# A change to a kernel

A Trainium2 kernel in Tile. Each change is traced through the code before it is run; then its result is given, and at the end why.

## The inputs

From the reference program:

~~~python
D_MODEL = 1024
BATCH = 1
SEQ = 1024
DEPTH = 1
CHUNK = 64
Q_BLOCK = 128
MIX = D_MODEL
W_LRU = MIX // 2
LRU_BLOCKS = 8
LRU_BW = W_LRU // LRU_BLOCKS
LRU_C = 8.0
CONV_A = 4
SB_HEADS = 4
SB_DH = MIX // 4 // SB_HEADS
SB_W = SB_HEADS * SB_DH
DF_HEADS = 4
DF_DV = MIX // 4 // DF_HEADS
DF_DQK = DF_DV // 2
DF_W = DF_HEADS * DF_DV
D_FF = ((8 * D_MODEL // 3 + 255) // 256) * 256
CONV_FF = 3
EPS = 1e-6
IN_SIZES = [W_LRU, W_LRU, SB_W, SB_W, SB_W, DF_W, DF_W, DF_W]
P_IN = sum(IN_SIZES)
kernel_name = 'hybrid_rglru_stickbreak_diffattn_convffn'
_drawn_inputs = setup_inputs
def setup_inputs(seed: int = 0) -> dict:
    key = jax.random.key(seed)
    ks = jax.random.split(key, 24)
    f32 = jnp.float32
    def nrm(k, shape, fan_in):
        return jax.random.normal(k, shape, f32) * (fan_in ** -0.5)
    def gain(k, shape):
        return 1.0 + 0.02 * jax.random.normal(k, shape, f32)
    def small(k, shape):
        return 0.01 * jax.random.normal(k, shape, f32)
    a_c = jax.random.uniform(ks[8], (DEPTH, W_LRU), f32, minval=0.9, maxval=0.999)
    a_base = a_c ** (1.0 / LRU_C)
    return {
        'x': jax.random.normal(ks[0], (BATCH, SEQ, D_MODEL), f32),
        'norm1_g': gain(ks[1], (DEPTH, D_MODEL)),
        'w_in': nrm(ks[2], (DEPTH, D_MODEL, P_IN), D_MODEL),
        'conv_a_w': nrm(ks[3], (DEPTH, CONV_A, W_LRU), CONV_A),
        'conv_a_b': small(ks[4], (DEPTH, W_LRU)),
        'w_rgate': nrm(ks[5], (DEPTH, LRU_BLOCKS, LRU_BW, LRU_BW), LRU_BW),
        'b_rgate': small(ks[6], (DEPTH, W_LRU)),
        'w_igate': nrm(ks[7], (DEPTH, LRU_BLOCKS, LRU_BW, LRU_BW), LRU_BW),
        'b_igate': small(ks[9], (DEPTH, W_LRU)),
        'lru_lambda': jnp.log(a_base) - jnp.log1p(-a_base),
        'lam_q1': 0.1 * jax.random.normal(ks[10], (DEPTH, DF_DQK), f32),
        'lam_k1': 0.1 * jax.random.normal(ks[11], (DEPTH, DF_DQK), f32),
        'lam_q2': 0.1 * jax.random.normal(ks[12], (DEPTH, DF_DQK), f32),
        'lam_k2': 0.1 * jax.random.normal(ks[13], (DEPTH, DF_DQK), f32),
        'subln_g': gain(ks[14], (DEPTH, DF_DV)),
        'w_out': nrm(ks[15], (DEPTH, MIX, D_MODEL), MIX),
        'norm2_g': gain(ks[16], (DEPTH, D_MODEL)),
        'w_ff_up': nrm(ks[17], (DEPTH, D_MODEL, 2 * D_FF), D_MODEL),
        'conv_ff_w': nrm(ks[18], (DEPTH, CONV_FF, 2 * D_FF), CONV_FF),
        'conv_ff_b': small(ks[19], (DEPTH, 2 * D_FF)),
        'w_ff_down': nrm(ks[20], (DEPTH, D_FF, D_MODEL), D_FF),
        'final_g': gain(ks[21], (D_MODEL,)),
    }
def setup_inputs(seed=0):
    import zlib
    import numpy as np
    out = dict(_drawn_inputs(seed))
    spreads = {}
    factors = {'norm1_g': 2.986,
     'b_rgate': 31.432,
     'b_igate': 30.299,
     'lam_q2': 200.0,
     'subln_g': 26.122,
     'norm2_g': 4.36,
     'conv_ff_b': 23.028,
     'final_g': 20.753,
     'conv_a_b': 3.01}
    for name, (base, spread) in spreads.items():
        noise = np.random.default_rng([zlib.crc32(name.encode()), seed]).standard_normal(out[name].shape)
        drawn = base * np.exp(spread * noise) if base else spread * noise
        out[name] = __import__('jax').numpy.asarray(drawn.astype(out[name].dtype))
    for name, factor in factors.items():
        out[name] = (out[name] * factor).astype(out[name].dtype)
    return out
~~~

## The kernel

This version passes the check below. Parts that the changes do not touch are left out, as marked.

~~~python
from contextlib import ExitStack
import concourse.bass as bass
import concourse.tile as tile
from concourse import bass_utils, mybir
from concourse.masks import make_identity
from concourse._compat import with_exitstack
F32 = mybir.dt.float32
F32R = mybir.dt.float32r
I32 = mybir.dt.int32
AF = mybir.ActivationFunctionType
ALU = mybir.AluOpType
PSUM = bass.MemoryType.PSUM
DRAM = bass.MemoryType.DRAM
P = 128
S = 1024
D = 1024
KT = D // P
HALF = 512
EPS = 1e-6
D_FF = 2816
NF = D_FF // P
LRU_C = 8.0
DF_SCALE = 32.0 ** -0.5
SB_SCALE = 64.0 ** -0.5
SLOPES = [2.0 ** (-2.0 * (h + 1)) for h in range(4)]
BIG = 1.0e30
LAM_INIT = 0.8 - 0.6 * 1.0
RSQRT_SEED = 0x5F3759DF
WARM = 14
WARM_T = 4
START = "n0 n1 t0 n2 t1 n3 t2 s1 t3 n4 s2 n5 t4 n6 t5 n7 s3 t6 t7".split()
VECTOR_HI = range(3, 23)
QUOTA = [5.0] * 32 + [4.0] * 16 + [4.8] * 10 + [0.0] * 6
CHORES = (1, 1, 2, 2, 2, 2, 2, 2)
P_COPY = "AAAAAAAA"
REST = (0, 1, 1, 1, 1, 9, 0, 0)
@with_exitstack
def hybrid_trunk(ctx: ExitStack, tc: tile.TileContext, x, norm1_g, w_in, conv_a_w, conv_a_b,
# ... lines 39 to 42 left out
    class Ordered:
        def __init__(self, engine):
            self.engine, self.before = engine, None
        def __getattr__(self, name):
            emit = getattr(self.engine, name)
            def call(*args, **kw):
                ins = emit(*args, **kw)
                if in_order[0]:
                    if self.before is not None:
                        tc.add_manual_dep(ins.ins, self.before.name,
                                          mybir.DependencyInfo(mybir.DependencyClass.NoSync,
                                                               mybir.DependencyReason.DATA),
                                          reason="written order")
                    self.before = ins.ins
                return ins
            return call
    V, A, T = Ordered(nc.vector), Ordered(nc.scalar), Ordered(nc.tensor)
    G = nc.gpsimd
    const = ctx.enter_context(tc.tile_pool(name="const", bufs=1))
    small = ctx.enter_context(tc.tile_pool(name="small", bufs=4))
    big = ctx.enter_context(tc.tile_pool(name="big", bufs=6))
    wst = ctx.enter_context(tc.tile_pool(name="wst", bufs=2))
    dram = ctx.enter_context(tc.tile_pool(name="dram", bufs=1, space=DRAM))
    ps2 = ctx.enter_context(tc.tile_pool(name="ps2", bufs=2, space=PSUM))
    bc = ExitStack()
    ps1 = bc.enter_context(tc.tile_pool(name="ps1", bufs=1, space=PSUM))
    table_use = [None]
    def act(*args, **kw):
        ins = A.activation(*args, **kw)
        if table_use[0] is not None:
            tc.add_manual_dep(ins.ins, table_use[0].name,
                              mybir.DependencyInfo(mybir.DependencyClass.NoSync, mybir.DependencyReason.DATA),
                              reason="table order")
        table_use[0] = ins.ins
    def b16(name, shape=(P, 8, HALF), dt=F32R):
        return big.tile(list(shape), dt, tag="b16", name=name)
    def two_banks(name):
        return ps2.tile([P, S], F32, tag="two", name=name)
    def bank_t(name):
        return ps1.tile([P, HALF], F32, tag="tp", name=name, bufs=3)
# ... lines 83 to 89 left out
    def add_cols(name, w2d, c0, dst=None):
        job_no[name] = len(jobs)
        jobs.append((name, w2d[:, c0:c0 + P].rearrange("(k p) c -> p k c", p=P), True, dst))
    def add_row(name, w2d, k, dst=None):
        job_no[name] = len(jobs)
        jobs.append((name, w2d[k * P:(k + 1) * P, :], False, dst))
    def load_to(n):
        while dma_done[0] < min(n, len(jobs)):
            name, src, cols, _ = jobs[dma_done[0]]
            shape = [P, 8, P] if cols else [P, D]
            if name in direct:
                raw = keep_dst["raw"](name)
            else:
                raw = wst.tile(shape, F32, tag="wraw", name=f"raw_{name}")
            nc.sync.dma_start(raw, src)
            raws[dma_done[0]] = raw
            dma_done[0] += 1
    def split_to(n):
        load_to(n)
        while split_done[0] < min(n, len(jobs)):
# ... lines 110 to 112 left out
            if dst is None:
                hi = wst.tile(shape, F32R, tag="whi", name=f"hi_{name}")
                lo = wst.tile(shape, F32R, tag="wlo", name=f"lo_{name}")
# ... lines 116 to 125 left out
    def weights(name):
        n = job_no[name]
        split_to(n + 1)
        load_to(n + 2)
        return parts.pop(name)
    def ahead(name, more=1):
        n = job_no[name]
        split_to(n + 1 + more)
        load_to(n + 3)
    FT = {}
# ... lines 136 to 143 left out
    def third():
        w = b16("third", (P, 2, 8, P))
        return w[:, 0], w[:, 1]
    for nm in first + later:
        add_cols(nm, w_in[0], FT[nm], third if nm == first[2] else None)
    STREAM = [6, 0, 1, 7, 4]
    KEEP = [2, 5, 3]
# ... lines 151 to 160 left out
    NH = NF // 2
    FO = [f for i in range(NH) for f in (i, i + NH)]
    ident = const.tile([P, P], F32, name="ident")
    make_identity(nc, ident)
    zero = const.tile([P, P], F32, name="zero")
    bones = const.tile([P, 2], F32, name="bones")
    pcol = const.tile([P, 32], F32, name="pcol")
    fcol = const.tile([P, 4 * 44], F32, name="fcol")
    gsub = const.tile([P, 1], F32, name="gsub")
    nlam = const.tile([P, 1], F32, name="nlam")
    spc = const.tile([P, 8], F32, name="spc")
    dfs = const.tile([P, 2], F32, name="dfs")
    eps = const.tile([P, 1], F32, name="eps")
    G.memset(eps, EPS)
    warm = const.tile([P, 1], F32, name="warm")
# ... lines 176 to 188 left out
    def rsqrt_start(xt, junk, scale):
        ss = small.tile([P, 1], F32, tag="ss", name="ss")
        A.activation(junk, xt, AF.Square, accum_out=ss)
        v = small.tile([P, 1], F32, tag="rv", name="rv")
        y = small.tile([P, 1], F32, tag="ry", name="ry")
        A.activation(y, ss, AF.Sqrt, scale=scale, bias=eps)
        V.tensor_scalar(v, ss, scale, EPS, ALU.mult, ALU.add)
        return v, y
    def rsqrt_end(v, y):
        q = small.tile([P, 1], F32, tag="rq", name="rq")
        V.reciprocal(y, y)
        V.scalar_tensor_tensor(q, y, y, v, ALU.mult, ALU.mult)
        V.tensor_scalar(q, q, -0.5, 1.5, ALU.mult, ALU.add)
        V.tensor_tensor(y, y, q, ALU.mult)
        return y
    def rsqrt_bits(ss, n, scale):
        v = small.tile([P, n], F32, tag="bv", name="bv", bufs=2)
        y = small.tile([P, n], F32, tag="by", name="by", bufs=2)
        q = small.tile([P, n], F32, tag="bq", name="bq", bufs=2)
# ... lines 208 to 216 left out
    def transpose_split(xg, hh, hl, t):
        q = (t % 4) * P
        for j in range(2):
            ps = bank_t(f"tp_{t}_{j}").rearrange("p (a b) -> p a b", a=4)
            for k in range(4):
                T.transpose(out=ps[:, k, :], in_=xg[:, (4 * j + k) * P:(4 * j + k + 1) * P], identity=ident)
            h = hh[:, 4 * j:4 * j + 4, q:q + P]
            A.copy(h, ps)
            V.tensor_tensor(hl[:, 4 * j:4 * j + 4, q:q + P], ps, h, ALU.subtract)
# ... lines 226 to 228 left out
    rec = rec_stack.enter_context(tc.tile_pool(name="rec", bufs=1))
    att = att_stack.enter_context(tc.tile_pool(name="att", bufs=1, side="right"))
    def at4(name):
        return att.tile([P, S + 8], F32, tag="at", name=name, bufs=7)
    def lr(name):
        return rec.tile([P, S + 8], F32, tag="lr", name=name, bufs=5)
    def c2(name, dt=F32R):
        return att.tile([P, HALF], dt, tag="c2", name=name, bufs=6)
    wm = ps1.tile([P, P], F32, tag="av", name="warm")
    for _ in range(WARM):
        T.matmul(wm[:, 0:P], lhsT=zero, rhs=zero, start=True, stop=True)
    gb1 = rec.tile([P, S], F32, tag="o", name="gb1", bufs=2)
    xts = []
    for t in range(8):
        if t < 4:
            xt = lr(f"x1_{t}")[:, 0:D]
        else:
            xt = att.tile([P, D], F32, tag="vt", name=f"x1_{t}", bufs=3) if t < 7 else at4(f"x1_{t}")[:, 0:D]
# ... lines 247 to 256 left out
    def mm3(ps, hi, lo, k, h, cs):
        T.matmul(ps, lhsT=hi[:, k, :], rhs=hTh[h][:, k, cs], start=(k == 0), stop=False)
        T.matmul(ps, lhsT=hi[:, k, :], rhs=hTl[h][:, k, cs], start=False, stop=False)
        T.matmul(ps, lhsT=lo[:, k, :], rhs=hTh[h][:, k, cs], start=False, stop=(k == KT - 1))
# ... lines 261 to 309 left out
    def setup_tab():
        tabi = at4("tabi")[:, 0:S].bitcast(I32)
        G.iota(tabi, pattern=[[-1, S]], base=896, channel_multiplier=1)
        V.tensor_copy(tab, tabi)
        V.scalar_tensor_tensor(tab, tab, -1.0, tab, ALU.mult, ALU.max)
        G.memset(tab[0:64, S - 64:S], BIG)
    qk = {}
    def keep_qk(key, scale):
        kind, slot, p = key[0], {"q": 0, "k": 2}[key[1]], int(key[2])
        def consume(h, ps):
            if (kind, p) not in qk:
                qk[kind, p] = b16(f"qk_{kind}{p}", (P, 4, S))
            cs = slice(h * HALF, (h + 1) * HALF)
            hi, lo = qk[kind, p][:, slot, cs], qk[kind, p][:, slot + 1, cs]
            if scale is None:
                A.copy(hi, ps)
                V.tensor_tensor(lo, ps, hi, ALU.subtract)
            else:
                A.activation(hi, ps, AF.Identity, scale=scale)
                V.scalar_tensor_tensor(lo, ps, scale, hi, ALU.mult, ALU.subtract)
        return consume
    vts = {}
    def values(key):
        def consume(h, ps):
            if h == 0:
                vts[key] = att.tile([P, 8, 2, 64], F32, tag="vt", name=f"v_{key}", bufs=3)
            sf = c2(f"vf_{key}_{h}", F32)
            A.copy(sf, ps)
            tp = bank_t(f"vp_{key}_{h}")
            for tb in range(4):
                T.transpose(out=tp[:, tb * P:(tb + 1) * P], in_=sf[:, tb * P:(tb + 1) * P], identity=ident)
            A.copy(vts[key][:, 4 * h:4 * h + 4, :, :], tp.rearrange("p (a b c) -> p a b c", a=4, b=2))
        return consume
# ... lines 343 to 345 left out
    def chore(n=1):
        for _ in range(n):
            if not chores:
                return
            if next(chores[0], "end") == "end":
                chores.pop(0)
# ... lines 352 to 367 left out
    def branch_y(c):
        def consume(h, ps):
            if h == 0:
                lru[c]["ya"] = lr(f"ya_{c}")
            A.copy(lru[c]["ya"][:, h * HALF:(h + 1) * HALF], ps)
            if h == 1:
                (chores if c < 3 else last_scan).append(recur_scan(c))
        return consume
    def recur_gates(c):
# ... lines 377 to 385 left out
        for nm in ("r", "i"):
            raw = st["w" + nm]
            gh = att.tile([P, P], F32R, tag="gw", name=f"gh{nm}_{c}", bufs=4)
            gl = att.tile([P, P], F32R, tag="gw", name=f"gl{nm}_{c}", bufs=4)
# ... lines 390 to 414 left out
        act(a, r, AF.Exp, scale=spc[:, c:c + 1])
        act(th, r, AF.Tanh, scale=spc[:, 4 + c:5 + c])
# ... lines 417 to 438 left out
    def store_mixed(kt, o, name, heads_apart=False):
        md = dram.tile([2, P, S], F32, name=f"m_{kt}")
# ... lines 441 to 466 left out
    def project(name):
        hi, lo = weights(name)
        for h in range(2):
            ps = bank_t(f"pj_{name}_{h}")
            for k in range(KT):
                mm3(ps, hi, lo, k, h, slice(0, HALF))
                if h == 0 and k == 5:
                    ahead(name)
                if k == KT - 1:
                    consumers[name](h, ps)
                yield
    def start_three(names, between):
        w = [parts.pop(nm) for nm in names]
        ps = [two_banks(f"pj_{nm}") for nm in names[:2]]
        for h in range(2):
            for i, nm in enumerate(names):
                bank = ps[i][:, h * HALF:(h + 1) * HALF] if i < 2 else bank_t(f"pj_{nm}_{h}")
                for k in range(KT):
                    mm3(bank, *w[i], k, h, slice(0, HALF))
                consumers[nm](h, bank)
                for fn in between.get((h, i), ()):
                    fn()
    done = set(first)
    def all_projections():
        for nm in later:
            yield from project(nm)
            done.add(nm)
    filler = all_projections()
    fed = [0]
    def fill_to(n):
        while fed[0] < n:
            fed[0] += 1
            next(filler, None)
    def need(*names):
        while not all(n in done for n in names):
            fed[0] += 1
            if next(filler, "end") == "end":
                return
# ... lines 505 to 522 left out
    def scores(kind, p, i, outs_, rows):
        W = P * (i + 1)
        t = qk[kind, p]
        for c0 in range(0, W, 512):
            n = max(256, min(512, W - c0))
            for m, (a, b) in enumerate(((0, 2), (0, 3), (1, 2))):
                for ps, r in outs_:
                    T.matmul(ps[:, c0:c0 + n], lhsT=t[r:r + rows, a, i * P:(i + 1) * P],
                             rhs=t[r:r + rows, b, c0:c0 + n], start=(m == 0), stop=(m == 2))
    sums = {}
    second = {}
    def part_a(kind, h, i, n):
        W = P * (i + 1)
        p, hh = h // 2, h % 2
        if kind == "d":
            mn = small.tile([P, 2], F32, tag="mn", name=f"mn_{h}_{i}")
            if (h % 2, i) == (0, 0):
                sums[h // 2] = small.tile([P, 16], F32, tag="s1", name=f"s1_{h // 2}", bufs=2)
            s1 = sums[h // 2][:, 8 * (h % 2) + i:8 * (h % 2) + i + 1]
            s2 = small.tile([P, 1], F32, tag="s2", name=f"s2_{h}_{i}")
# ... lines 543 to 571 left out
        held[n] = (gam, bet)
        yield
    def part_b(kind, h, i, held):
        W = P * (i + 1)
# ... lines 576 to 586 left out
    def weighted(ptiles, vt, hh, j, put, name, nh):
        av = ps1.tile([P, P], F32, tag="av", name=f"av_{name}")
        held = []
        def gather(c, pt):
            for b in (2, 3, 0, 1):
                kb, qi = 1 - b // 2, b % 2
                if c == j and b == 0:
                    continue
                T.matmul(av[64 * qi:64 * qi + 64, :], lhsT=vt[:, 2 * c + kb, hh, :], rhs=pt[:, b * P:(b + 1) * P],
                         start=(c == 0 and kb == 0), stop=(c == j and kb == qi))
# ... lines 597 to 617 left out
    def put_split(o, hh, j):
        def put(av):
            A.copy(o[:, 512 * hh + P * j:512 * hh + P * j + P], av)
        return put
    def put_plain(o, hh, j):
        def put(av):
            for qi in range(2):
                c0 = P * (2 * j + qi)
                (V.tensor_copy if (hh, j) == (1, 2) else A.copy)(o[64 * hh:64 * hh + 64, c0:c0 + P], av[64 * qi:64 * qi + 64, :])
        return put
    def sub_norm(p, o):
# ... lines 629 to 632 left out
        ss = bank_t(f"ssq_{p}")
# ... lines 634 to 638 left out
        m2 = small.tile([P, 16], F32, tag="m2", name=f"m2_{p}", bufs=2)
# ... lines 640 to 659 left out
    tiles = [("d", h, i) for h in range(4) for i in range(8)]
# ... lines 661 to 665 left out
    def load_mixed():
        for g in range(4):
            mixed[g] = b16(f"mx{g}", (P, 8, 2, 256))
        for g in range(4):
            for kt in STREAM + KEEP[:-2]:
                if kt in mix_dram:
                    load_mixed_tile(g, kt)
                elif g == 0:
                    late.append(kt)
    def load_mixed_tile(g, kt):
        cs = slice(g * 256, (g + 1) * 256)
        nc.sync.dma_start(mixed[g][:, kt].bitcast(F32), mix_dram[kt][:, :, cs].rearrange("a p s -> p a s"))
# ... lines 678 to 692 left out
    held = {}
# ... lines 694 to 696 left out
    def drain(gen):
        for _ in gen:
            pass
    def tile_a(n):
        if n >= len(tiles):
            return
        kind, h, i = tiles[n]
        yield from part_a(kind, h, i, n)
    quota = 0.0
    drain(tile_a(0))
    for n, (kind, h, i) in enumerate(tiles):
# ... lines 708 to 738 left out
        for at, pc_ in enumerate(sched):
# ... lines 740 to 746 left out
        if i % 2 == 1:
# ... lines 748 to 751 left out
            if outs[kind, p] is None:
                outs[kind, p] = rec.tile([P, S], F32, tag="o", name=f"o_{kind}{p}", bufs=2)
# ... lines 754 to 766 left out
    acc = []
    ff = ctx.enter_context(tc.tile_pool(name="ff", bufs=1, side="right"))
    def x4(name, shape=(P, 8, P), dt=F32R):
        return ff.tile(list(shape), dt, tag="x4", name=name, bufs=6)
    def sc(name, shape=(P, 8, P), dt=F32):
        return ff.tile(list(shape), dt, tag="sc", name=name, bufs=2)
    def cv_t(name):
        return ff.tile([P, S], F32, tag="cv", name=name, bufs=2)
    def w2_t(i, name, shape=(P, D), dt=F32):
        return ff.tile(list(shape), dt, tag=f"w2{i}", name=name)
    def snap(tag, name, n=HALF):
        return ff.tile([P, n], F32, tag=tag, name=name)
    keep_dst["f"] = lambda kt: (x4(f"kh_{kt}", (P, D)), x4(f"kl_{kt}", (P, D)))
    keep_dst["raw"] = lambda name: cv_t(f"raw_{name}")
    gb2 = w2_t(0, "gb2")
    cfw = conv_ff_w.rearrange("a b (r p) -> (a b r) p", p=P)
    cfb = conv_ff_b.rearrange("a (r p) -> (a r) p", p=P)
    frows = [snap(tg, f"frow{j}", P)[0:88, :] for j, tg in enumerate(("sa", "sb"))]
    def load_ff():
        nc.sync.dma_start(gb2, norm2_g.broadcast_to([P, D]))
        nc.sync.dma_start(frows[0], cfw[0:88])
        nc.sync.dma_start(frows[1][0:44], cfw[88:132])
        nc.sync.dma_start(frows[1][44:88], cfb)
    def setup_ff():
        for j in range(2):
            pf = bank_t(f"pf{j}")
            T.transpose(out=pf[:, 0:88], in_=frows[j], identity=ident[0:88, 0:88])
            V.tensor_copy(fcol[:, 88 * j:88 * j + 88], pf[:, 0:88])
    x2_dram = dram.tile([4, P, D], F32, name="x2_dram")
    qdram = [dram.tile([7, 2, P, HALF], F32, name=f"qd_{i}") for i in range((NH + 1) // 2)]
    hns = {}
    B = {}
    started = {}
    def norm2_a(t, ps):
        V.tensor_tensor(acc[t], acc[t], ps, ALU.add)
        started[t] = rsqrt_start(acc[t], ps, 1.0 / D)
    def norm2_b(t):
        r = rsqrt_end(*started.pop(t))
        xg = cv_t(f"xg2_{t}")
        V.scalar_tensor_tensor(xg, acc[t], r, gb2, ALU.mult, ALU.mult)
        hns[t] = xg
        if t < 4:
            nc.sync.dma_start(x2_dram[t], acc[t])
    def norm2(t, ps):
        norm2_a(t, ps)
        norm2_b(t)
    def quarter(name):
        return b16(name, (P, 2, 4, HALF))
    def norm2_t(t):
        if t == 0:
            B["h"], B["l"] = b16("h2h"), b16("h2l")
        transpose_split(hns.pop(t), B["h"], B["l"], t)
    def banks_of(t):
        xg = hns.pop(t)
        res = []
        for j in range(2):
            ps = bank_t(f"tp_{t}_{j}").rearrange("p (a b) -> p a b", a=4)
            for k in range(4):
                T.transpose(out=ps[:, k, :], in_=xg[:, (4 * j + k) * P:(4 * j + k + 1) * P], identity=ident)
            res.append(ps)
        return res
    t12, t3f = {}, {}
    def sub(o, a, b):
        V.tensor_tensor(o, a, b, ALU.subtract)
    def tq(t):
        return slice((t % 4) * P, (t % 4 + 1) * P)
    def halves4(tile_):
        return tile_[:, 0], tile_[:, 1]
    def last_tokens(t, beside=None):
        q = tq(t)
        if t == 4:
            B["T1"], B["22"], B["T2"] = quarter("T1"), quarter("B22"), quarter("T2")
            B["T4"] = fin.tile([P, 2, 4, HALF], F32R, tag="acc03", name="T4")
        if t == 5:
            t12[t] = (t12[4][0], snap("sb", "t2f_5").rearrange("p (a b) -> p a b", a=4))
        else:
            t12[t] = halves4(x4(f"t12_{t}", (P, 2, 4, P), F32) if t == 7 else sc(f"t12_{t}", (P, 2, 4, P)))
        if t % 2 == 0:
            t3f[t], t3f[t + 1] = halves4(sc(f"t3f_{t}", (P, 2, 4, P)) if t == 4
                                         else x4(f"t3f_{t}", (P, 2, 4, P), F32))
        t1f, t2f = t12[t]
        b22, t1, t2 = B["22"], B["T1"], B["T2"]
        ps0, ps1 = banks_of(t)
        sub(t1f, ps0, B["h"][:, 0:4, q])
        A.copy(t3f[t], ps0)
        if t == 7:
            c22 = snap("sb", "c22").rearrange("p (a b) -> p a b", a=4)
            A.copy(c22, ps1)
        sub(t1f, t1f, B["l"][:, 0:4, q])
        if t < 7:
            c22 = ps1
            A.copy(b22[:, 0, :, q], c22)
        sub(t2f, ps1, t1f)
        A.copy(t1[:, 0, :, q], t1f)
        A.copy(t2[:, 0, :, q], t2f)
        def rest():
            sub(t3f[t], c22, t3f[t])
            sub(b22[:, 1, :, q], c22, b22[:, 0, :, q])
        if t < 7:
            rest()
        sub(t1[:, 1, :, q], t1f, t1[:, 0, :, q])
        sub(t2[:, 1, :, q], t2f, t2[:, 0, :, q])
        if t == 7:
            A.copy(b22[:, 0, :, q], c22)
            rest()
    def t3_parts(t):
        if t == 4:
            B["T3"] = quarter("T3")
        q, t3 = tq(t), B["T3"]
        A.copy(t3[:, 0, :, q], t3f[t])
        sub(t3[:, 1, :, q], t3f[t], t3[:, 0, :, q])
    def t4_sum(t, eng):
        q, f = tq(t), t12[t][1]
        eng.tensor_tensor(f, f, B["h"][:, 4:8, q], ALU.subtract)
        eng.tensor_tensor(f, f, B["l"][:, 4:8, q], ALU.subtract)
    def t4_parts(t, eng):
        q, t4, f = tq(t), B["T4"], t12[t][1]
        A.copy(t4[:, 0, :, q], f)
        eng.tensor_tensor(t4[:, 1, :, q], f, t4[:, 0, :, q], ALU.subtract)
    rg, rv, wx, wy, wz, ww = {}, {}, {}, {}, {}, {}
    def load_cols(n, which, tile_):
        c0 = (FO[n] + (NF if which == "v" else 0)) * P
        nc.sync.dma_start(tile_, w_ff_up[0, :, c0:c0 + P].rearrange("(k p) c -> p k c", p=P))
        (rv if which == "v" else rg)[n] = tile_
    def raw_t(name):
        return wst.tile([P, 8, P], F32, tag="wraw", name=name)
    def load_pair(n):
        if n < NF:
            load_cols(n, "g", raw_t(f"rg_{n}"))
            load_cols(n, "v", sc(f"rv_{n}"))
    def split(hi, lo, raw):
        A.copy(hi, raw)
        sub(lo, raw, hi)
    def prep_x(n, part="hl"):
        if "h" in part:
            if n < 2:
                hi = wst.tile([P, 8, P], F32R, tag="whi", name=f"xh_{n}")
                lo = wst.tile([P, 8, P], F32R, tag="wlo", name=f"xl_{n}")
            else:
                hi, lo = x4(f"xh_{n}"), x4(f"xl_{n}")
            wx[n] = (hi, lo)
            A.copy(hi, rg[n])
        if "l" in part:
            sub(wx[n][1], rg[n], wx[n][0])
    def prep_w(n, part="hl"):
        if "h" in part:
            w = w2_t((n + 1) % 2, f"w_{n}", (P, 2, 4, P), F32R)
            ww[n] = (w[:, 0], w[:, 1])
            A.copy(w[:, 0], rv[n][:, 4:8])
        if "l" in part:
            sub(ww[n][1], rv[n][:, 4:8], ww[n][0])
    def prep_s(n, part="yz"):
        g, v = rg[n], rv[n]
        if "y" in part:
            V.tensor_tensor(v[:, 4:8], v[:, 0:4], v[:, 4:8], ALU.add)
            sub(v[:, 0:4], g[:, 0:4], v[:, 0:4])
        if "z" in part:
            sub(g[:, 0:4], v[:, 4:8], g[:, 0:4])
            sub(g[:, 4:8], g[:, 4:8], g[:, 0:4])
    def prep_yz(name, n):
        hi, lo = x4(f"{name}h_{n}"), x4(f"{name}l_{n}")
        one, two = (rv[n][:, 4:8], rg[n][:, 0:4]) if name == "y" else (rv[n][:, 0:4], rg[n][:, 4:8])
        A.copy(hi[:, 0:4], one)
        A.copy(hi[:, 4:8], two)
        sub(lo[:, 0:4], one, hi[:, 0:4])
        sub(lo[:, 4:8], two, hi[:, 4:8])
        (wy if name == "y" else wz)[n] = (hi, lo)
    def product(ps, w, k0, b, begin, skip=False, ks=range(4)):
        hi, lo = w
        bh, bl = b
        for k in ks:
            T.matmul(ps, lhsT=hi[:, k0 + k, :], rhs=bh(k), start=(begin and k == 0), stop=False,
                     skip_group_check=skip)
            T.matmul(ps, lhsT=hi[:, k0 + k, :], rhs=bl(k), start=False, stop=False, skip_group_check=skip)
            T.matmul(ps, lhsT=lo[:, k0 + k, :], rhs=bh(k), start=False, stop=(k == 3), skip_group_check=skip)
    def b_(name):
        if name in ("11", "21"):
            k0 = 0 if name == "11" else 4
            return (lambda k: B["h"][:, k0 + k, :]), (lambda k: B["l"][:, k0 + k, :])
        return (lambda k: B[name][:, 0, k, :]), (lambda k: B[name][:, 1, k, :])
    H0, H1 = slice(0, HALF), slice(HALF, S)
    ad, be, p1, u2, cg, cvl, ga, va = {}, {}, {}, {}, {}, {}, {}, {}
    def prod1(n, ks=range(4)):
        if n not in ad:
            ad[n] = two_banks(f"ad_{n}")
        product(ad[n][:, H0], wx[n], 0, b_("11"), True, ks=ks)
    def copy1(n):
        if n >= 2:
            A.copy(ad[n][:, H1], ad[n][:, H0])
            return
        p1[n] = snap("sa", f"p1_{n}")
        A.copy(p1[n], ad[n][:, H0])
    def prod2(n):
        product(ad[n][:, H1], wx.pop(n), 4, b_("21"), n < 2, n >= 2)
    def c11(n):
        cg[n] = wst.tile([P, S], F32, tag="whi", name=f"cg_{n}")
        if n >= 2:
            A.copy(cg[n][:, H0], ad.pop(n)[:, H1])
        else:
            V.tensor_tensor(cg[n][:, H0], p1.pop(n), ad[n][:, H1], ALU.add)
    def tap0(name, c, f):
        cv = cv_t(name)
        A.activation(cv, c, AF.Identity, bias=ffb(f), scale=ffw(2, f))
        return cv
    def taps(cv, c, f):
        for k in (1, 0):
            d = 2 - k
            V.scalar_tensor_tensor(cv[:, d:], c[:, 0:S - d], ffw(k, f), cv[:, d:], ALU.mult, ALU.add)
    def gate_tap0(n):
        if n >= 0:
            ga[n] = tap0(f"ga_{n}", cg[n], FO[n])
    def gate_taps(n):
        if n >= 0:
            taps(ga[n], cg.pop(n), FO[n])
    def val_taps(n):
        if n >= 0:
            taps(va[n], cvl.pop(n), NF + FO[n])
    def silu(n):
        if n >= 0:
            A.activation(ga[n], ga[n], AF.Silu)
    gt = {}
    QN = ("11", "S1", "S2", "S4", "S3", "12", "22")
    def quart(name, i, n=1):
        if n == 1:
            return qdram[i // 2][QN.index(name), i % 2]
        return qdram[i // 2][QN.index(name)].rearrange("f p s -> p f s")
    def s3_sum(i):
        if i >= 0:
            g0 = gt[2 * i]
            sub(g0[:, H1], g0[:, H0], g0[:, H1])
            nc.sync.dma_start(quart("S3", i), g0[:, H1])
    def s_sums(i):
        if i >= 0:
            g0, g1 = gt.pop(2 * i), gt.pop(2 * i + 1)
            sub(g1[:, H1], g1[:, H1], g0[:, H1])
            nc.sync.dma_start(quart("S2", i), g1[:, H1])
            V.tensor_tensor(g0[:, H0], g0[:, H0], g1[:, H1], ALU.add)
            nc.sync.dma_start(quart("S1", i), g0[:, H0])
            sub(g1[:, H0], g1[:, H0], g1[:, H1])
            nc.sync.dma_start(quart("S4", i), g1[:, H0])
    def gated(n):
        if n >= 0:
            i = n // 2
            g = wst.tile([P, S], F32, tag="wlo" if n % 2 else "whi", name=f"g_{n}")
            V.tensor_tensor(g, va.pop(n), ga.pop(n), ALU.mult)
            gt[n] = g
            if n % 2 == 0:
                nc.sync.dma_start(quart("11", i), g[:, H0])
            else:
                nc.sync.dma_start(quart("12", i), g[:, H0])
                nc.sync.dma_start(quart("22", i), g[:, H1])
    def bank_s(i, name):
        return psd.tile([P, HALF], F32, tag=f"s{(i + 3) % 4}", name=name, bufs=1)
    u3, pb, pe = {}, {}, {}
    def prod5(n):
        pb[n] = bank_s(2 * n, f"b_{n}")
        product(pb[n], wy[n], 0, b_("T1"), True)
    def prod6(n):
        product(ad[n][:, H0], wy.pop(n), 4, b_("T2"), False, True)
    def prod4(n):
        pe[n] = bank_s(2 * n + 1, f"e_{n}")
        product(pe[n], ww.pop(n), 0, b_("T4"), True)
    def prod7(n):
        product(ad[n][:, H0], wz[n], 0, b_("T3"), False, True)
    def prod3(n):
        product(pb[n], wz[n], 4, b_("22"), False, True)
        if n < NF - 1:
            wz.pop(n)
    def copy2(n):
        u2[n] = snap("sb", f"u2_{n}")
        A.copy(u2[n], ad[n][:, H0])
    def copy3(n):
        u3[n] = snap("sa", f"u3_{n}")
        A.copy(u3[n], ad[n][:, H0])
    def c22_c21(n, beside=lambda: None, behind=lambda: None):
        cvl[n] = wst.tile([P, S], F32, tag="wlo", name=f"cv_{n}")
        va[n] = cv_t(f"va_{n}")
        V.tensor_tensor(cvl[n][:, H1], u3[n], u5 if n == NF - 1 else pb[n], ALU.add)
        beside()
        V.tensor_tensor(cvl[n][:, H0], u3.pop(n), pe.pop(n), ALU.subtract)
        for h in (H1, H0):
            A.activation(va[n][:, h], cvl[n][:, h], AF.Identity, bias=ffb(NF + FO[n]), scale=ffw(2, NF + FO[n]))
        behind()
    def c12(n):
        V.tensor_tensor(cg[n][:, H1], u2.pop(n), pb[n], ALU.add)
    u5 = None
    def frame(n, nxt):
        nonlocal u5
        if n >= 2:
            prod1(n)
        if n > 2:
            c11(n - 1)
        if n > 0:
            c22_c21(n - 1, lambda: prep_w(n + 1, "h") if 0 < n < NF - 1 else None,
                    lambda: prep_w(n + 1, "l") if 0 < n < NF - 1 else None)
            if n % 2 == 0:
                s3_sum(n // 2 - 1)
            val_taps(n - 1)
        if n >= 2:
            copy1(n)
        if n == 1:
            prod5(n)
        if n > 0:
            prod3(n - 1)
            c12(n - 1)
            prep_yz("z", n)
        load_pair(n + 2)
        if n > 0:
            gate_tap0(n - 1)
        if n >= 2:
            prod2(n)
        nxt(0)
        if n > 0:
            gate_taps(n - 1)
        if n != 1:
            prod5(n)
        nxt(1)
        if n % 2 == 1:
            s_sums((n - 3) // 2)
        if n == NF - 1:
            u5 = x4("u5", (P, HALF), F32)
            A.copy(u5, pb[n])
        prod6(n)
        copy2(n)
        if n > 0:
            silu(n - 1)
        nxt(2)
        if n == NF - 1:
            prod3(n)
        prod4(n)
        if n > 0:
            gated(n - 1)
        nxt(3)
        prod7(n)
        copy3(n)
    def operands(n):
        def step(i):
            if i == 0:
                if n >= 2:
                    prep_x(n, "h")
                if n < 2:
                    prep_w(n, "h")
            elif i == 1:
                if n >= 2:
                    prep_x(n, "l")
                if n < 2:
                    prep_w(n, "l")
                prep_s(n)
            else:
                prep_yz("y", n)
        return step
    def out_mm(ps, t, kt, hi, lo, begin, end):
        m = mixed[t // 2][:, kt]
        tsl = slice((t % 2) * P, (t % 2 + 1) * P)
        for n in range(2):
            ns = slice(n * HALF, (n + 1) * HALF)
            T.matmul(ps[:, ns], lhsT=m[:, 0, tsl], rhs=hi[:, ns], start=begin, stop=False)
            T.matmul(ps[:, ns], lhsT=m[:, 0, tsl], rhs=lo[:, ns], start=False, stop=False)
            T.matmul(ps[:, ns], lhsT=m[:, 1, tsl], rhs=hi[:, ns], start=False, stop=end)
    NS = len(STREAM)
    for grp in range(4):
        toks = (2 * grp, 2 * grp + 1)
        pss = {t: two_banks(f"oc_{t}") for t in toks}
        for ki, kt in enumerate(STREAM + (KEEP if grp == 0 else [])):
            nm = f"wo{grp}_{kt}"
            hi, lo = weights(nm)
            ahead(nm)
            if kt in KEEP:
                kept[kt] = (hi, lo)
            for t in toks:
                out_mm(pss[t], t, kt, hi, lo, ki == 0, ki == 7)
            if grp == 0:
                chore(REST[ki])
                if ki == 7:
                    rec_stack.close()
                    fin = ctx.enter_context(tc.tile_pool(name="fin", bufs=1))
                    acc03 = fin.tile([P, 4, D], F32, tag="acc03", name="acc03")
                    acc += [acc03[:, t, :] for t in range(4)]
                    acc += [fin.tile([P, D], F32, name=f"acc_{t}") for t in range(4, 8)]
            if ki == (7 if grp == 0 else 1):
                for t in toks:
                    nc.sync.dma_start(acc[t], x[0, t * P:(t + 1) * P, :])
                if grp == 0:
                    load_ff()
            if ki == 2 and grp == 1:
                setup_ff()
            if ki == 3 and grp in (1, 2):
                for t in (2 * grp - 2, 2 * grp - 1):
                    norm2_t(t)
            if grp == 3:
                if ki == 1:
                    in_order[0] = True
                    load_cols(1, "g", w2_t(1, "rg_1a"))
                    last_tokens(4)
                    t4_sum(4, V)
                if ki == 2:
                    load_cols(0, "g", raw_t("rg_0"))
                    load_cols(0, "v", raw_t("rv_0"))
                    ahead(f"wo3_{STREAM[3]}")
                    last_tokens(5)
                    t4_sum(5, V)
                if ki == 4:
                    t4_parts(4, V)
                    prep_x(1)
                    prep_x(0)
                    t4_parts(5, V)
        if grp == 0:
            for t in toks:
                norm2(t, pss[t])
            continue
        for t in toks:
            for i, kt in enumerate(KEEP):
                out_mm(pss[t], t, kt, *kept[kt], False, i == len(KEEP) - 1)
            if grp == 3 and t == 6:
                norm2_a(t, pss[t])
                prep_w(0)
                norm2_b(t)
            elif grp == 3:
                norm2_a(t, pss[t])
            else:
                norm2(t, pss[t])
    prod1(0, range(2))
    prep_s(0, "y")
    norm2_b(7)
    last_tokens(6)
    prep_s(0, "z")
    prod1(0, range(2, 4))
    prod2(0)
    prep_yz("y", 0)
    last_tokens(7)
    prod1(1)
    copy1(0)
    prod2(1)
    c11(0)
    copy1(1)
    for t in (6, 7):
        t4_sum(t, V)
        t4_parts(t, V)
    prep_yz("z", 0)
    load_pair(1)
    for t in range(4, 8):
        t3_parts(t)
    c11(1)
    bc.close()
    psd = ctx.enter_context(tc.tile_pool(name="psd", bufs=1, space=PSUM))
    for i in range(4):
        psd.tile([P, HALF], F32, tag=f"s{i}", name=f"s{i}", bufs=1)
    for n in range(NF - 1):
        frame(n, operands(n + 1))
    dw = {}
    PRODS = (("11", "a"), ("S1", "b"), ("S2", "b"), ("S4", "c"), ("S3", "a"), ("12", "d"), ("22", "d"))
    STEPS = [(k, j) for k in range(7) for j in range(6)]
    def dw_at(which, j):
        f = 2 * j + (0 if which in "ab" else 12)
        if f // 4 not in dw:
            dw[f // 4] = b16(f"dw_{f // 4}", (P, 4, D), F32)
        cols = H0 if which in "ad" else H1
        return dw[f // 4][:, f % 4:f % 4 + (1 if j == 5 else 2), cols]
    def load_b(which, j):
        r0 = (2 * j + (0 if which in "ab" else NH)) * P
        n = 1 if j == 5 else 2
        nc.sync.dma_start(dw_at(which, j), w_ff_down[0, r0:r0 + n * P, H0 if which in "ad" else H1]
                          .rearrange("(f p) s -> p f s", p=P))
    LOAD_B = [("a", j) for j in range(6)] + [("b", j) for j in range(6)] + [("c", j) for j in range(6)]
# ... lines 1231 to 1234 left out
    A_TAGS = ["wraw", "wraw"]
    def load_b_to(n):
        while b_done[0] < min(n, len(LOAD_B)):
            load_b(*LOAD_B[b_done[0]])
            b_done[0] += 1
    def load_a_to(n):
        while a_done[0] < min(n, len(STEPS)):
# ... lines 1242 to 1244 left out
            if j == 5:
                araw[s_] = wst.tile([P, 1, HALF], F32, tag=tag, name=f"ar_{s_}")
                nc.sync.dma_start(araw[s_][:, 0], quart(PRODS[k][0], 2 * j))
            else:
                sh = (P, 2, HALF)
                araw[s_] = w2_t(1, "ar_3", sh) if s_ == 3 else wst.tile(list(sh), F32, tag=tag, name=f"ar_{s_}")
# ... lines 1251 to 1253 left out
    def b_tiles(s_):
        sh = (P, 2, HALF)
        if s_ == 0:
            return sc("bh_0", sh, F32R), w2_t(1, "bl_0", sh, F32R)
        if s_ == 1:
            return sc("bh_1", sh, F32R), w2_t(0, "bl_1", sh, F32R)
        turn = (s_ - s_ // 6 - 2) % 3
        if turn == 1:
            return sc(f"bh_{s_}", sh, F32R), sc(f"bl_{s_}", sh, F32R)
        pool, tag = (wst, "wraw") if turn == 0 else (ff, "cv")
        return tuple(pool.tile(list(sh), F32R, tag=tag, name=f"b{c}_{s_}", bufs=2) for c in "hl")
    def prep(s_, part="ab"):
# ... lines 1266 to 1287 left out
        if "b" in part:
            raw = dw_at(which, j)
            if j == 5:
                hi, lo = (ff.tile([P, 1, HALF], F32R, tag=tag, name=f"b_{s_}{tag}") for tag in ("sa", "sb"))
# ... lines 1292 to 1299 left out
    def bank_of(k, t):
        if k in (1, 3, 5):
            if not pv:
                pv.extend((two_banks("v_0"), two_banks("v_1")))
            return pv[t // 2][:, (t % 2) * HALF:(t % 2 + 1) * HALF]
        if t not in pu:
            pu[t] = psd.tile([P, HALF], F32, tag=f"s{(3, 0, 1, 2)[t]}", name=f"u_{t}", bufs=1)
        return pu[t]
# ... lines 1308 to 1310 left out
        ts_ = slice(t * P, (t + 1) * P)
        ps = bank_of(k, t)
# ... lines 1313 to 1320 left out
    def step_mm(s_):
        for t in range(4):
            down_mm(s_, t)
    def add_to(t, cs, ps, op=ALU.add):
        V.tensor_tensor(acc[t][:, cs], acc[t][:, cs], ps, op)
    GOES = ([(0, H0)], [(4, H1)], [(0, H1)], [(0, H1)], [(4, H0), (4, H1)], [(0, H0)])
    todo = []
    def flush(k):
        for t in range(4):
            for t0, cs in GOES[k]:
                todo.append(lambda t=t, t0=t0, cs=cs: add_to(t0 + t, cs, bank_of(k, t)))
            if k in (3, 4):
                todo.append(lambda t=t: right_half(GOES[k][0][0] + t))
            if k == 5:
                todo.append(lambda t=t: left_a(t))
                if t > 0:
                    todo.append(lambda t=t: left_b(t - 1))
        if k == 5:
            todo.append(lambda: left_b(3))
    def o_view(t):
        i = 12 + 2 * t if t < 4 else 2 * (t - 4)
        return dw[i // 4][:, i % 4:i % 4 + 2, H1 if t < 4 else H0]
    ssr, left = {}, {}
    def right_half(t):
        ssr[t] = small.tile([P, 1], F32, tag="sr", name=f"sr_{t}", bufs=8)
        o = o_view(t)[:, 1]
        A.activation(o, acc[t][:, H1], AF.Square, accum_out=ssr[t])
        V.tensor_scalar(ssr[t], ssr[t], 1.0 / D, EPS, ALU.mult, ALU.add)
        V.tensor_tensor(o, acc[t][:, H1], gfin[:, H1], ALU.mult)
    def left_a(t):
        sl = small.tile([P, 1], F32, tag="sl", name=f"sl_{t}")
        v = small.tile([P, 1], F32, tag="rv", name="rv")
        y = small.tile([P, 1], F32, tag="ry", name="ry")
        A.activation(o_view(t)[:, 0], acc[t][:, H0], AF.Square, accum_out=sl)
        A.activation(y, sl, AF.Sqrt, scale=1.0 / D, bias=ssr[t])
        left[t] = (sl, v, y)
    def left_b(t):
        o = o_view(t)
        sl, v, y = left.pop(t)
        V.tensor_scalar(v, sl, 1.0 / D, ssr[t], ALU.mult, ALU.add)
        r = rsqrt_end(v, y)
        A.activation(o[:, 1], o[:, 1], AF.Identity, scale=r)
        V.scalar_tensor_tensor(o[:, 0], acc[t][:, H0], r, gfin[:, H0], ALU.mult, ALU.mult)
        nc.sync.dma_start(out[0, t * P:(t + 1) * P, H1], o[:, 1])
        nc.sync.dma_start(out[0, t * P:(t + 1) * P, H0], o[:, 0])
    def final_left(t):
        add_to(t, H0, bank_of(6, t - 4), ALU.subtract)
        left_a(t)
        left_b(t)
    last = NF - 1
    def start_down(i):
        if i == 0:
            load_a_to(1)
            load_b_to(1)
            load_a_to(2)
            load_b_to(4)
        elif i == 2:
            prep(0, "a")
        elif i == 3:
            prep(0, "b")
            prep(1, "a")
    frame(last, start_down)
    acc03 = fin.tile([P, 4, D], F32, tag="acc03", name="acc03b")
    for t in range(4):
        acc[t] = acc03[:, t, :]
# ... lines 1386 to 1427 left out
_INS = ['x', 'norm1_g', 'w_in', 'conv_a_w', 'conv_a_b', 'w_rgate', 'b_rgate', 'w_igate', 'b_igate',
        'lru_lambda', 'lam_q1', 'lam_k1', 'lam_q2', 'lam_k2', 'subln_g', 'w_out', 'norm2_g',
        'w_ff_up', 'conv_ff_w', 'conv_ff_b', 'w_ff_down', 'final_g']
_OUTS = [((1, 1024, 1024), 'float32')]
def kernel(**inputs):
# ... lines 1433 to 1439 left out
    for name in _INS:
        a = _np.ascontiguousarray(inputs[name])
        arrays[f"in_{name}_dram"] = a
        args.append(nc.dram_tensor(f"in_{name}_dram", a.shape, _mybir.dt.from_np(a.dtype), kind="ExternalInput").ap())
    for i, (shape, dtype) in enumerate(_OUTS):
        dt = _mybir.dt.from_np(_np.dtype(dtype))
        args.append(nc.dram_tensor(f"out_{i}_dram", shape, dt, kind="ExternalOutput").ap())
# ... lines 1447 to 1451 left out
~~~

## The check

Each version is built for the chip and then run in the instruction-level simulator with its race detector on. The run must end, and the outputs must be finite and agree with the reference within bounds. A version can fail by a data race, a semaphore race, a deadlock, NaN or inf, wrong values, a read of memory that it has not written, or a refusal by the build. The simulator fills memory that was never written with NaN and refuses most reads of bytes that still belong to an earlier tile. Tile gives a tile its slot at its first write; tiles of one tag take their slots in the order in which the code first writes them, while other ready work may be reordered; a deadlock over slots is found when the kernel is built. The race detector takes semaphore waits and drains, with what follows from them, as order. Queue order serves between TensorE's matmuls and transposes, except in the row-tile case below; on another engine it does not order a compute instruction's write after an earlier compute instruction's read, whatever the distance. It also counts as data races, when nothing orders them, two engines on one PSUM bank and 32-partition quadrant, reads included; two matmuls from different row tiles of one tiling mode into one bank and quadrant; and two Pool instructions in which different Q7 cores both read or both write the same 16 partitions, the cores being counted from each operand's start partition. A wait on an engine's compute instruction covers its earlier compute instructions. Most reads of SBUF or PSUM bytes last written under another tensor's name are refused, padding included.

## Change 1, to the kernel above

~~~diff
--- before.py
+++ after.py
@@ -797,6 +797,21 @@
     hns = {}
     B = {}
     started = {}
+    def norm2_add(t, ps):
+        V.tensor_tensor(acc[t], acc[t], ps, ALU.add)
+        ss = small.tile([P, 1], F32, tag="ss", name="ss")
+        y = small.tile([P, 1], F32, tag="ry", name="ry")
+        A.activation(ps, acc[t], AF.Square, accum_out=ss)
+        A.activation(y, ss, AF.Sqrt, scale=1.0 / D, bias=eps)
+        started[t] = (ss, y)
+    def norm2_r(t):
+        ss, y = started[t]
+        v = small.tile([P, 1], F32, tag="rv", name="rv")
+        V.tensor_scalar(v, ss, 1.0 / D, EPS, ALU.mult, ALU.add)
+        started[t] = rsqrt_end(v, y)
+    def norm2_x(t):
+        hns[t] = cv_t(f"xg2_{t}")
+        V.scalar_tensor_tensor(hns[t], acc[t], started.pop(t), gb2, ALU.mult, ALU.mult)
     def norm2_a(t, ps):
         V.tensor_tensor(acc[t], acc[t], ps, ALU.add)
         started[t] = rsqrt_start(acc[t], ps, 1.0 / D)
@@ -832,8 +847,7 @@
         return slice((t % 4) * P, (t % 4 + 1) * P)
     def halves4(tile_):
         return tile_[:, 0], tile_[:, 1]
-    def last_tokens(t, beside=None):
-        q = tq(t)
+    def t12_tiles(t):
         if t == 4:
             B["T1"], B["22"], B["T2"] = quarter("T1"), quarter("B22"), quarter("T2")
             B["T4"] = fin.tile([P, 2, 4, HALF], F32R, tag="acc03", name="T4")
@@ -844,31 +858,48 @@
         if t % 2 == 0:
             t3f[t], t3f[t + 1] = halves4(sc(f"t3f_{t}", (P, 2, 4, P)) if t == 4
                                          else x4(f"t3f_{t}", (P, 2, 4, P), F32))
+    def t3_b22(t, c22):
+        q, b22 = tq(t), B["22"]
+        sub(t3f[t], c22, t3f[t])
+        sub(b22[:, 1, :, q], c22, b22[:, 0, :, q])
+    def last_tokens(t):
+        t12_tiles(t)
+        q = tq(t)
         t1f, t2f = t12[t]
         b22, t1, t2 = B["22"], B["T1"], B["T2"]
         ps0, ps1 = banks_of(t)
         sub(t1f, ps0, B["h"][:, 0:4, q])
         A.copy(t3f[t], ps0)
-        if t == 7:
-            c22 = snap("sb", "c22").rearrange("p (a b) -> p a b", a=4)
-            A.copy(c22, ps1)
         sub(t1f, t1f, B["l"][:, 0:4, q])
-        if t < 7:
-            c22 = ps1
-            A.copy(b22[:, 0, :, q], c22)
+        A.copy(b22[:, 0, :, q], ps1)
         sub(t2f, ps1, t1f)
         A.copy(t1[:, 0, :, q], t1f)
         A.copy(t2[:, 0, :, q], t2f)
-        def rest():
-            sub(t3f[t], c22, t3f[t])
-            sub(b22[:, 1, :, q], c22, b22[:, 0, :, q])
-        if t < 7:
-            rest()
+        t3_b22(t, ps1)
         sub(t1[:, 1, :, q], t1f, t1[:, 0, :, q])
         sub(t2[:, 1, :, q], t2f, t2[:, 0, :, q])
-        if t == 7:
-            A.copy(b22[:, 0, :, q], c22)
-            rest()
+    c22s = {}
+    def last_t1(t):
+        t12_tiles(t)
+        q, t1 = tq(t), B["T1"]
+        ps0, ps1 = banks_of(t)
+        c22s[t] = snap("sa" if t == 6 else "sb", f"c22_{t}").rearrange("p (a b) -> p a b", a=4)
+        sub(t12[t][0], ps0, B["h"][:, 0:4, q])
+        sub(t12[t][0], t12[t][0], B["l"][:, 0:4, q])
+        A.copy(t1[:, 0, :, q], t12[t][0])
+        A.copy(t3f[t], ps0)
+        A.copy(c22s[t], ps1)
+    def last_t1_low(t):
+        sub(B["T1"][:, 1, :, tq(t)], t12[t][0], B["T1"][:, 0, :, tq(t)])
+    def last_t2(ts_):
+        for t in ts_:
+            sub(t12[t][1], c22s[t], t12[t][0])
+            A.copy(B["T2"][:, 0, :, tq(t)], t12[t][1])
+        for t in ts_:
+            sub(B["T2"][:, 1, :, tq(t)], t12[t][1], B["T2"][:, 0, :, tq(t)])
+    def last_b22(t):
+        A.copy(B["22"][:, 0, :, tq(t)], c22s[t])
+        t3_b22(t, c22s[t])
     def t3_parts(t):
         if t == 4:
             B["T3"] = quarter("T3")
@@ -951,19 +982,12 @@
             ad[n] = two_banks(f"ad_{n}")
         product(ad[n][:, H0], wx[n], 0, b_("11"), True, ks=ks)
     def copy1(n):
-        if n >= 2:
-            A.copy(ad[n][:, H1], ad[n][:, H0])
-            return
-        p1[n] = snap("sa", f"p1_{n}")
-        A.copy(p1[n], ad[n][:, H0])
+        A.copy(ad[n][:, H1], ad[n][:, H0])
     def prod2(n):
-        product(ad[n][:, H1], wx.pop(n), 4, b_("21"), n < 2, n >= 2)
+        product(ad[n][:, H1], wx.pop(n), 4, b_("21"), False, True)
     def c11(n):
         cg[n] = wst.tile([P, S], F32, tag="whi", name=f"cg_{n}")
-        if n >= 2:
-            A.copy(cg[n][:, H0], ad.pop(n)[:, H1])
-        else:
-            V.tensor_tensor(cg[n][:, H0], p1.pop(n), ad[n][:, H1], ALU.add)
+        A.copy(cg[n][:, H0], ad.pop(n)[:, H1])
     def tap0(name, c, f):
         cv = cv_t(name)
         A.activation(cv, c, AF.Identity, bias=ffb(f), scale=ffw(2, f))
@@ -1054,8 +1078,7 @@
         nonlocal u5
         if n >= 2:
             prod1(n)
-        if n > 2:
-            c11(n - 1)
+        c11(n - 1)
         if n > 0:
             c22_c21(n - 1, lambda: prep_w(n + 1, "h") if 0 < n < NF - 1 else None,
                     lambda: prep_w(n + 1, "l") if 0 < n < NF - 1 else None)
@@ -1157,18 +1180,20 @@
                 if ki == 1:
                     in_order[0] = True
                     load_cols(1, "g", w2_t(1, "rg_1a"))
-                    last_tokens(4)
-                    t4_sum(4, V)
                 if ki == 2:
                     load_cols(0, "g", raw_t("rg_0"))
                     load_cols(0, "v", raw_t("rv_0"))
-                    ahead(f"wo3_{STREAM[3]}")
+                    ahead(f"wo3_{STREAM[3]}", 0)
+                    last_tokens(4)
+                if ki == 3:
+                    ahead(f"wo3_{STREAM[4]}", 0)
+                    t4_sum(4, V)
                     last_tokens(5)
-                    t4_sum(5, V)
                 if ki == 4:
                     t4_parts(4, V)
                     prep_x(1)
                     prep_x(0)
+                    t4_sum(5, V)
                     t4_parts(5, V)
         if grp == 0:
             for t in toks:
@@ -1178,40 +1203,55 @@
             for i, kt in enumerate(KEEP):
                 out_mm(pss[t], t, kt, *kept[kt], False, i == len(KEEP) - 1)
             if grp == 3 and t == 6:
-                norm2_a(t, pss[t])
                 prep_w(0)
-                norm2_b(t)
+                norm2_add(t, pss[t])
+                prep_s(0, "y")
+                norm2_r(t)
             elif grp == 3:
-                norm2_a(t, pss[t])
+                norm2_add(t, pss[t])
             else:
                 norm2(t, pss[t])
-    prod1(0, range(2))
-    prep_s(0, "y")
-    norm2_b(7)
-    last_tokens(6)
+    norm2_x(6)
+    prod1(0)
     prep_s(0, "z")
-    prod1(0, range(2, 4))
+    norm2_r(7)
+    norm2_x(7)
+    copy1(0)
+    last_t1(6)
+    prod1(1)
+    last_t1_low(6)
+    prep_yz("y", 0)
     prod2(0)
-    prep_yz("y", 0)
-    last_tokens(7)
-    prod1(1)
-    copy1(0)
-    prod2(1)
-    c11(0)
     copy1(1)
-    for t in (6, 7):
-        t4_sum(t, V)
-        t4_parts(t, V)
-    prep_yz("z", 0)
+    last_t1(7)
+    last_t1_low(7)
     load_pair(1)
-    for t in range(4, 8):
-        t3_parts(t)
-    c11(1)
+    load_pair(2)
     bc.close()
     psd = ctx.enter_context(tc.tile_pool(name="psd", bufs=1, space=PSUM))
     for i in range(4):
         psd.tile([P, HALF], F32, tag=f"s{i}", name=f"s{i}", bufs=1)
-    for n in range(NF - 1):
+    prod5(0)
+    last_t2((6, 7))
+    prod6(0)
+    copy2(0)
+    for t in (6, 7):
+        t4_sum(t, V)
+    for t in (6, 7):
+        t4_parts(t, V)
+    prod4(0)
+    prep_yz("z", 0)
+    for t in (6, 7):
+        last_b22(t)
+    for t in range(4, 8):
+        t3_parts(t)
+    prod2(1)
+    prep_w(1)
+    prep_s(1)
+    prod7(0)
+    copy3(0)
+    prep_yz("y", 1)
+    for n in range(1, NF - 1):
         frame(n, operands(n + 1))
     dw = {}
     PRODS = (("11", "a"), ("S1", "b"), ("S2", "b"), ("S4", "c"), ("S3", "a"), ("12", "d"), ("22", "d"))
~~~

### Trace

1. Hunks in the diff's order.
   - New `norm2_add`, `norm2_r`, `norm2_x`: norm2 in three parts, with tags `ss`, `ry`, `rv`, `rq` (bufs 4) and `cv`.
   - `last_tokens` is cut into `t12_tiles`, `t3_b22` and a body for t = 4, 5.
   - New `last_t1`, `last_t1_low`, `last_t2`, `last_b22` serve t = 6, 7, with `c22s[6]` in tag `sa` and `c22s[7]` in tag `sb`.
   - `copy1`, `prod2`, `c11` lose the n < 2 path: bank H1 is now always seeded by a copy.
   - `frame` calls `c11(n - 1)` for every n.
   - Group 3: `last_tokens(4)` moves to ki 2 and `last_tokens(5)` to ki 3; `ahead(..., 0)`.
   - The tail after the groups is rewritten. Frame 0 is unrolled before the loop, which now starts at 1.

2. norm2 pieces. `norm2_add` writes the square into `ps` as junk, as `rsqrt_start` did with the same PSUM operand, and `ss` and `y` are written before `norm2_r` reads them. Two tokens hold two `ss` and two `ry` tiles out of four slots. `started[t]` becomes the result of `rsqrt_end` and is popped in `norm2_x`. `acc[6]` and `acc[7]` are written before that. Closed.

3. Group 3 moves. At ki 2, `ahead(nm)` for `wo3_1` already splits through `wo3_7` and loads through `wo3_4`, so `ahead(f"wo3_{STREAM[3]}", 0)` adds nothing. The split of `wo3_4` falls to `ahead(nm)` at ki 3. Does `rv_0` in `wraw` then wait in a circle? It waits at most for that split, and no printed instruction up to the split needs `rv_0`; its first reader is `prep_w(0)` after ki 4. Which raws are in `direct` is left out, so `cv` use by weights cannot be fully formed. `xg2_4` and `xg2_5` are transposed at ki 2 and 3, before `norm2_x(6)` wants a `cv` slot.

4. Seeded H1 for n = 0, 1. `prod2` now uses start=False onto a bank that the scalar engine wrote. The Trainium skill's PSUM page says that such a write changes no written-bits, so the bits must already be set. `ad_0` and `ad_1` take the slots of `oc_6` and `oc_7`, whose `out_mm` calls wrote all 512 columns of both banks over 128 partitions. No start=True touches H1 afterwards: `prod1` starts only in H0, a different bank. The bits are set, so the sum accumulates onto the seed.

5. `c11` and `ad`. `c11(0)` pops `ad[0]` in frame(1); `prod6(0)`, `copy2(0)`, `prod7(0)` and `copy3(0)` all come earlier in the tail. For n = 2, `prod1(2)` needs the slot of `ad_0`, last read by `c11(0)` one frame before. For n = 3, `ad_1` is last read by `c11(1)` in frame(2). No circle here.

6. Loads. `load_pair(1)` and `load_pair(2)` need both `wraw` slots (released after `prep_yz("z", 0)`) and two `sc` slots: `t12_6`, last read by `t4_parts(6)`, and `t3f_4`, last read by `t3_parts(5)`. All these readers stand before `prep_w(1)` and `prep_s(1)`, the first users of pair 1. Frame(1) loads pair 3, so none is skipped.

7. Tag `w20`/`w21`. `w_0` takes `w21` after `prep_x(1)` read `rg_1a`. `w_1` takes `w20` after `norm2_x(7)`, the last reader of `gb2`. `w_2` follows `prod4(0)`. These orders hold.

8. Tags `sa` and `sb`. `snap` makes tiles in pool `ff`, whose bufs is 1, and passes no bufs: one slot per tag. First writes in `sb`, in order: `frow1`, `t2f_5`, `c22_7`, `u2_0`.
   - `t2f_5` is last read in `t4_parts(5)` at ki 4, so `A.copy(c22s[t], ps1)` in `last_t1(7)` gets its slot.
   - `u2_0` is first written in `copy2(0)` by `A.copy(u2[n], ad[n][:, H0])`, and needs `c22_7` released.
   - Who reads `c22_7`? `last_t2((6, 7))` does, through `sub(t12[t][1], c22s[t], t12[t][0])`, before `copy2(0)`. But `last_b22(7)` does too: `A.copy(B["22"][:, 0, :, tq(t)], c22s[t])`, then `t3_b22(t, c22s[t])` with two subtractions on the vector engine.

9. Where does `last_b22(7)` stand? The tail reads: `prod5(0)`, `last_t2((6, 7))`, `prod6(0)`, `copy2(0)`, the t4 sums and parts, `prod4(0)`, `prep_yz("z", 0)`, then `last_b22(t)`. So three readers of `c22_7` come after the first write of `u2_0` in the same one-slot tag.

10. Can the scheduler lift `last_b22(7)` above `copy2(0)`? `in_order[0] = True` is set at group 3, ki 1, and no printed line clears it. From then on `Ordered.call` adds a dependency from each scalar-engine instruction to the one before it. The copy in `last_b22(7)` therefore depends, through that chain, on the copy in `copy2(0)`. The circle is: `copy2(0)` waits for the slot; the slot is released only after every accessor of `c22_7`; one accessor is the scalar copy in `last_b22(7)`; that copy is ordered after `copy2(0)`. Another slot cannot serve, since the tag has one. In the old code the late `c22` reads stood inside `last_tokens(7)`, ahead of frame(0)'s `copy2`, which is why the same tag worked.

11. The sister tag: `c22_6` is in `sa`, and `u3_0` is first written in `copy3(0)`, after `last_b22(6)`. That one is in order, so only `sb` is wrong.

12. Remaining places, briefly. `prod5(0)` needs T1 for tokens 4 to 7: the high and low parts of 6 and 7 come from `last_t1` and `last_t1_low`, all before it. `prod6(0)` needs T2, filled by `last_t2`; `prod4(0)` needs T4, filled by `t4_parts`. `bc.close()` comes after the last `bank_t` reads. `t4_sum` overwrites `t12[t][1]` only after `last_t2` has read it. `prep_yz("z", 0)` reads halves finished by `prep_s(0, "z")`.

13. Weighing. One fault was found, and it is certain on every schedule: the one-slot tag `sb` with the written order on the scalar engine forms a cycle. It is met while Tile schedules, before any data moves, so values and races are not reached. The forecast is a slot deadlock found at build, between `u2_0` and `c22_7`.

Verdict before the run: it deadlocks (chance of passing: 4 in 100).

### Result

The version deadlocked.

~~~text
DeadlockException: Deadlock detected!
Tile rg_1_5199 (needed by I-5200, InstDMACopy from kernel.py::920) is waiting for a slot of tag 'wraw' of pool 'wst' (bufs=2); all of that tag's slots are held by rg_0_4948, rv_0_4950.
Tile acc03b_8422 (needed by I-8507, InstDMACopy from kernel.py::1439) is waiting for a slot of tag 'acc03' of pool 'fin' (bufs=1); all of that tag's slots are held by T4_4955.
Tile rv_1_5201 (needed by I-5202, InstDMACopy from kernel.py::920) is waiting for a slot of tag 'sc' of pool 'ff' (bufs=2); all of that tag's slots are held by t12_6_5130, t3f_4_4957.
Tile u2_0_5246 (needed by I-5247, InstTensorCopy from kernel.py::49) is waiting for a slot of tag 'sb' of pool 'ff' (bufs=1); all of that tag's slots are held by c22_7_5192.
If the tiles on a line above must be live at the same time, raise bufs= for their tag or give some of them another tag.
  line 1487, in kernel: with _tile.TileContext(nc) as tc:
~~~

## Trying a fix

Steps 8 to 10 found this: u2_0_5246, the copy in copy2(0), waits for the sole sb slot, held by c22_7_5192 until last_b22(7). Its wraw, sc and acc03 lines are work stalled behind that. A repair must place those readers before copy2(0).

~~~diff
--- before.py
+++ after.py
@@ -1235,4 +1235,6 @@
     last_t2((6, 7))
     prod6(0)
+    for t in (6, 7):
+        last_b22(t)
     copy2(0)
     for t in (6, 7):
@@ -1242,6 +1244,4 @@
     prod4(0)
     prep_yz("z", 0)
-    for t in (6, 7):
-        last_b22(t)
     for t in range(4, 8):
         t3_parts(t)
~~~

Every reader of c22_7 now precedes copy2(0) in written order, so the sb slot is free for u2_0. The moved calls need only c22_6, c22_7, t3f and B22, all ready; t3_parts still follows them. Six x4 slots hold t3f_6, yh_0, yl_0, t12_7, zh_0, zl_0 before yh_1 reuses yh_0's. The seeded banks for n = 0, 1 and left-out lines remain the risk; a pass is likely. Chance of passing: 84 in 100.

The patched version passed the check.

The run confirms that the patch cures the build's cycle; the patched version was not run on a chip. Moving `last_b22(6)` as well orders more than the fault asked, since the reads of `c22_6` only have to precede `copy3(0)`, and neither call was tested alone. What is given up is the place of `copy2(0)`, the t4 work, `prod4(0)` and `prep_yz("z", 0)` ahead of the `B["22"]` parts. The try's "must" is too strict: giving `c22_7` or `u2_0` a tag with a spare slot, if memory has room, would also break this cycle.

## Why change 1 failed

Tile frees a slot only after every access to its tile, so in a one-slot tag all reads of the old tile must be able to run before the next tile's first write. This is Tile's slot rule; the written order that `Ordered.call` imposes leaves no way round it. The original kernel was safe because `last_tokens(7)` finished its `c22` reads before frame 0's `copy2`.

On a chip. The build stops while the instructions are being ordered, so no program exists and nothing reaches a chip.

The trace in hindsight. Steps 8 to 10 decided the case, and the patched version's pass bears them out. Step 11 also holds by the printed order: in the changed code `last_b22(6)` stood before `copy3(0)`. The patch moved that call too, so its pass does not test the order that step 11 judged.

One loose phrase is in step 12: "reads halves finished by `prep_s(0, "z")`". Only `rg[0][:, 4:8]` is finished there; `rv[0][:, 0:4]` is last written by the "y" part. Both are done before `prep_yz("z", 0)`, so the step's conclusion stands.

Step 6 holds as an order: its loads were stalled behind the `sb` cycle, and they completed once that was gone.

Step 3 rested on left-out lines for `direct` and the job order. The message settles that `rg_0` and `rv_0` did get the `wraw` slots. The trace named no second fault, and the run showed none.

To carry over. When a change moves a buffer's last uses later, or the first write of another tile of its tag earlier, list the first writes of that tag and check that every access to the old tile can run before the write that needs its slot, especially where written order is forced on an engine.
